# A change to a kernel

A Trainium2 kernel in raw Bass. Each change is traced through the code before it is run; then its result is given, and at the end why.

## The inputs

From the reference program:

~~~python
D_MODEL = 1024
BATCH = 1
SEQ = 512
DEPTH = 2
HEAD_DIM = 64
MEM_LEN = 256
NORM_EPS = 1e-6
Q_BLOCK = 128
NEG_INF = -1e30
FORCE_SCORE = 1e9
NSA_HEADS = 8
NSA_KV_HEADS = 2
NSA_GROUP = NSA_HEADS // NSA_KV_HEADS
NSA_CMP_LEN = 32
NSA_CMP_STRIDE = 16
NSA_SEL_LEN = 64
NSA_TOP_N = 8
NSA_WINDOW = 512
NSA_Q_BLOCK = 64
SWA_HEADS = 8
SWA_KV_HEADS = 2
SWA_GROUP = SWA_HEADS // SWA_KV_HEADS
SWA_WINDOW = 128
MLA_HEADS = 8
MLA_Q_RANK = 256
MLA_KV_RANK = 128
MLA_NOPE_DIM = 64
MLA_ROPE_DIM = 32
MLA_V_DIM = 64
ROPE_THETA = 10000.0
FOX_HEADS = 8
XA_HEADS = 4
N_BRANCH = 4
BRANCH_WIDTH = 512
D_FF = ((8 * D_MODEL + 3 * 256 - 1) // (3 * 256)) * 256
NSA_Q_COLS = NSA_HEADS * HEAD_DIM
NSA_KV_COLS = NSA_KV_HEADS * HEAD_DIM
SWA_Q_COLS = SWA_HEADS * HEAD_DIM
SWA_KV_COLS = SWA_KV_HEADS * HEAD_DIM
FOX_COLS = FOX_HEADS * HEAD_DIM
IN_COLS = sum(IN_SPLITS)
kernel_name = "hybrid_nsa_swa_mla_fox_gated_trunk"
~~~

The reference program's inputs, by name, type and shape:

~~~text
x: float32 [1, 512, 1024]
mem: float32 [1, 256, 1024]
positions: int32 [1, 512]
mix_norm_pre: float32 [2, 1024]
w_in: float32 [2, 1024, 4032]
nsa_cmp_w: float32 [2, 2, 32, 64, 64]
nsa_cmp_pe: float32 [2, 2, 32, 64]
swa_sinks: float32 [2, 8]
mla_q_norm: float32 [2, 256]
mla_w_q_up: float32 [2, 256, 768]
mla_kv_norm: float32 [2, 128]
mla_w_kv_up: float32 [2, 128, 1024]
fox_f_bias: float32 [2, 8]
w_branch: float32 [2, 4, 512, 1024]
w_gate: float32 [2, 4, 1024, 1024]
w_out: float32 [2, 1024, 1024]
mix_norm_post: float32 [2, 1024]
xa_norm_pre: float32 [2, 1024]
xa_mem_norm: float32 [2, 1024]
xa_w_q: float32 [2, 1024, 256]
xa_w_kv: float32 [2, 1024, 512]
xa_w_o: float32 [2, 256, 1024]
xa_norm_post: float32 [2, 1024]
ffn_norm_pre: float32 [2, 1024]
ffn_w_in: float32 [2, 1024, 5632]
ffn_w_out: float32 [2, 2816, 1024]
ffn_norm_post: float32 [2, 1024]
~~~

## The kernel

This version passes the check below. Parts that the changes do not touch are left out, as marked.

~~~python
import math
from contextlib import ExitStack
import concourse.bass as bass
import numpy as np
from concourse import mybir
from concourse.alu_op_type import AluOpType as ALU
F32 = mybir.dt.float32
F32R = mybir.dt.float32r
I32 = mybir.dt.int32
ACT = mybir.ActivationFunctionType
P = 128
S = 512
NT = S // P
D = 1024
KT = D // P
L = 2
M = 256
MT = M // P
EPS = 1e-6
HD = 64
H = 8
KVH = 2
XH = 4
CMP_LEN, CMP_STRIDE = 32, 16
NC = (S - CMP_LEN) // CMP_STRIDE + 1
NCP = NC + 1
WINDOW = 128
ROT = 32
QR, KVR = 256, 128
BW = 512
NB = 4
FF = ((8 * D + 3 * 256 - 1) // (3 * 256)) * 256
FK = FF // P
BIG = 1e30
NO_SINK = 3e38
CREDIT = 2
RING = 4
# ... lines 38 to 40 left out
R_F, R_G, R_R = 0, 32, 64
R_END = R_R + ROT
TURNED = slice(R_R, P)
def offsets(parts):
    at, out = 0, {}
    for name, n in parts:
        out[name] = at
        at += n
    return out, at
UNITS = [("misc", 1), ("nsa", 10), ("gate0", 8), ("swa", 6), ("br0", 4), ("gate1", 8), ("mla", 3), ("br1", 4),
         ("qup", 2), ("kvup", 2), ("gate2", 8), ("br2", 4), ("fox", 12), ("gate3", 8), ("br3", 4), ("wout", 8),
         ("xq", 2), ("xkv", 4), ("xo", 2), ("ffin", 2 * FK), ("ffout", 3 * KT)]
UB, NU = offsets(UNITS)
CHUNKS = [("misc", 1), ("nsa", 10), ("cmp", 2), ("gate0", 8), ("swa", 6), ("br0", 8), ("gate1", 8), ("mla", 3),
          ("br1", 8), ("qup", 8), ("kvup", 8), ("gate2", 8), ("br2", 8), ("fox", 12), ("gate3", 8), ("br3", 8),
          ("wout", 8), ("xq", 2), ("xkv", 4), ("xo", 8), ("ffin", 2 * FK), ("ffout", KT)]
CB, NCH = offsets(CHUNKS)
PASSES = [("cmp", 8), ("sel", 8), ("win", 8), ("swa", 8), ("mla", 8), ("fox", 8), ("xa", XH)]
HB, NHD = offsets(PASSES)
TURNS = [("v_cmp", 1), ("cmp", 32), ("v_sel", 1), ("sel", 32), ("v_win", 1), ("win", 32),
         ("v_swa", 1), ("swa", 32), ("v_mla", 4), ("mla", 32), ("v_fox", 4), ("fox", 32), ("v_xa", 2), ("xa", 16)]
TB, NTN = offsets(TURNS)
ITEMS = [("cmp", 4), ("sel", 4), ("win", 4), ("swa", 4), ("mla", 8), ("fox", 4), ("xa", 2)]
IB, NIT = offsets(ITEMS)
OUTS = [("nsa", 4), ("swa", 8), ("mla", 8), ("fox", 8), ("xa", XH)]
OB, NOUT = offsets(OUTS)
GROUPED = [("cmp", 1), ("sel", 1), ("win", 1), ("swa", 1)]
KGB, NKG = offsets(GROUPED)
NORMS = [("mix_pre", KT), ("mlaq", 2), ("mlakv", 1), ("mix_post", KT), ("xa_pre", KT), ("xa_post", KT),
         ("ffn_pre", KT), ("ffn_post", KT)]
SQB, NSQ = offsets(NORMS)
NB_OF = {name: i for i, (name, _) in enumerate(NORMS)}
NNORM = len(NORMS)
SPLITS = [("mix_pre", KT), ("mlaq", 2), ("mlakv", 1), ("merged", KT), ("xa_pre", KT), ("mem", KT), ("ffn_pre", KT),
          ("ffa", FK)]
SPB, NSP = offsets(SPLITS)
SPLIT_INS = [("mix_pre", KT), ("mlaq", 2), ("mlakv", 1), ("xa_pre", KT), ("mem", KT), ("ffn_pre", KT)]
SIB, NSI = offsets(SPLIT_INS)
assert NU % 2 == 0 and NCH % 2 == 0 and NTN % 2 == 0 and NHD % 2 == 0, (NU, NCH, NTN, NHD)
GAINS = [("mix_pre", KT), ("mix_post", KT), ("xa_pre", KT), ("mem", KT), ("xa_post", KT), ("ffn_pre", KT),
         ("ffn_post", KT), ("mlaq", QR // P), ("mlakv", KVR // P)]
GB, NG = offsets(GAINS)
PARTS = [("cmp", 2), ("br0", 4), ("br1", 4), ("qup", 6), ("kvup", 6), ("br2", 4), ("br3", 4), ("xo", 6)]
PTB, NPT = offsets(PARTS)
NMG = (NB - 1) * KT
RESIDS = [("mix_post", KT), ("xa_post", KT), ("ffn_post", KT)]
RB, NRS = offsets(RESIDS)
PJ_Q = 0
SWA_AT = [4, 5, 10, 15, 6, 7]
PJ_K = {"cmp": 4, "sel": 6, "win": 8, "swa": SWA_AT[4], "fox": 4, "xa": 2}
PJ_V = {"cmp": 5, "sel": 7, "win": 9, "swa": SWA_AT[5], "fox": 8, "xa": 4}
LATENT_AT = [8, 9, 11]
PJ_KV, PJ_N = 8, 16
TWO_PI = 2 * math.pi
MAGIC = 1.5 * 2.0 ** 23
def two_pi_parts():
    parts, rest = [], TWO_PI
    for _ in range(3):
        unit = 2.0 ** (math.floor(math.log2(rest)) - 6)
        parts.append(math.floor(rest / unit) * unit)
        rest -= parts[-1]
    return parts + [rest]
class Pass:
    def __init__(self, name, grouped=False, slopes=False, sink=False, gate=None, filler=(), heads=H):
        self.name, self.grouped, self.slopes, self.sink = name, grouped, slopes, sink
        self.gate, self.filler, self.heads = gate, filler, heads
        self.steps = NT * heads
        self.ahead = 12
        self.rate = -(-(24 * len(filler) - self.ahead) // self.steps) if filler else 0
    def done_at(self, n):
        return -(-(24 * (n + 1) - self.ahead) // self.rate) - 1
    def split_at(self, n):
        done = self.done_at(n - 1)
        return -1 if n == 0 else done + 1 + (2 - done) % 4 * (self.rate <= 6)
    def copied_at(self, n):
        done = self.done_at(n)
        return done + 1 + (3 - done) % 4 * (self.rate <= 6)
    def q_chunk(self, n):
        return SWA_AT[n] if self.name == "swa" else n
    def keys(self, i):
        if self.name == "cmp":
            return 0, NCP
        if self.name == "xa":
            return 0, M
        lo = max(i - 1, 0) if self.name == "swa" else 0
        return lo * P, (i + 1 - lo) * P
    def tiles(self, i):
        k0, w = self.keys(i)
        return (1, w) if w < P else (w // P, P)
    def slope(self, h):
        return 2.0 ** -(h + 1) if self.slopes else 1.0
    def item(self, h):
        if self.name == "mla":
            return h, h % 2, slice(0, P)
        return h // 2, (h // 2) % 2, slice(h % 2 * HD, (h % 2 + 1) * HD)
    def key_slot(self, h):
        return h // (H // KVH) if self.grouped else self.item(h)[1]
    def staged_at(self, n):
        span = self.steps // dict(ITEMS)[self.name]
        return 0 if n == 1 else span * (n - 1) + 1
def whole(name):
    return [(name, k) for k in range(dict(UNITS)[name])]
CMP = Pass("cmp", grouped=True, slopes=True, gate=0, filler=whole("gate0")[:5])
SEL = Pass("sel", grouped=True, slopes=True, gate=1, filler=whole("gate0")[5:] + whole("swa")[:2])
WIN = Pass("win", grouped=True, slopes=True, gate=2, filler=whole("swa")[2:])
SWA = Pass("swa", grouped=True, slopes=True, sink=True, filler=whole("gate1") + whole("mla"))
MLA = Pass("mla", filler=whole("gate2"))
FOX = Pass("fox", filler=whole("gate3"))
XA = Pass("xa", heads=XH)
def build(nc, x, mem, positions, mix_norm_pre, w_in, nsa_cmp_w, nsa_cmp_pe, swa_sinks, mla_q_norm, mla_w_q_up,
# ... lines 151 to 153 left out
    with ctx:
        def sb(name, shape, dt=F32, stack=ctx):
            return stack.enter_context(nc.sbuf_tensor(name, shape, dt))
        def sem(name):
            return ctx.enter_context(nc.semaphore(name))
        trunk = sb("trunk", [P, KT, S])
        w_f32 = sb("w_f32", [P, 2, 1024])
        w_hi = sb("w_hi", [P, 2, 1024], F32R)
        w_lo = sb("w_lo", [P, 2, 1024], F32R)
        h_hi = sb("h_hi", [P, KT, S], F32R)
        h_lo = sb("h_lo", [P, KT, S], F32R)
        wide = sb("wide", [P, KT, S])
        ring = sb("ring", [P, RING, S])
        work, squares = ring[:, 0:2, :], ring[:, 2:4, :]
        ident = sb("ident", [P, P])
        ones = sb("ones", [P, P])
        dist = sb("dist", [P, (NT * (NT + 1) // 2) * P])
        dist_swa = sb("dist_swa", [P, NT, 2 * P])
        dist_cmp = sb("dist_cmp", [P, NT, NCP])
        mask = sb("mask", [P, S])
        cos_sin = sb("cos_sin", [P, S])
        narrow = sb("narrow", [P, S])
        gains = sb("gains", [P, L * NG])
        cmp_pe = sb("cmp_pe", [P, L * 2 * CMP_LEN])
        f_bias = sb("f_bias", [H, L])
        head_sink = sb("head_sink", [P, L * H, 2])
        head_now = sb("head_now", [P, H, 2])
        evac_scale = sb("evac_scale", [P, 2, 12])
        pick = sb("pick", [P, H], F32R)
        with ExitStack() as norms:
            square_sum = sb("square_sum", [P, S], F32, norms)
        cum_rows = sb("cum_rows", [P, S], F32R)
        row_sees = sb("row_sees", [P, NT])
        gate_tanh = sb("gate_tanh", [P, NT, 3 * H])
        coef = sb("coef", [P, 3, NT, H])
        mean_sq = sb("mean_sq", [P, NT])
        rstd = sb("rstd", [P, NT])
        half_neg = sb("half_neg", [P, NT])
        zero = sb("zero", [P, 1])
        neg_max = sb("neg_max", [P, 4])
        row_sum = sb("row_sum", [P, 4])
        sink_exp = sb("sink_exp", [P, 4])
        whole_sum = sb("whole_sum", [P, 4])
        over_sum = sb("over_sum", [P, 4])
        kg32 = sb("kg32", [HD, KVH, NCP])
        x_spill = nc.dram_tensor("x_spill", (P, KT, S), F32, kind="Internal").ap()
        mem_hat = nc.dram_tensor("mem_hat", (P, KT, M), F32, kind="Internal").ap()
        acc = [ctx.enter_context(nc.psum_tensor(f"acc{k}", [P, S], F32)) for k in range(2)]
        scores = [ctx.enter_context(nc.psum_tensor(f"scores{k}", [P, S], F32)) for k in range(2)]
        turn = [ctx.enter_context(nc.psum_tensor(f"turn{k}", [P, S], F32)) for k in range(2)]
        o_acc = [ctx.enter_context(nc.psum_tensor(f"o_acc{k}", [P, S], F32)) for k in range(2)]
# ... lines 205 to 236 left out
        wide_flat = wide[:, :, :].rearrange("p a b -> p (a b)")
        x_tok = wide_flat.rearrange("p (t d) -> p t d", t=NT)
        block_w = [wide_flat.rearrange("p (l e) -> p l e", l=CMP_LEN), block_wv]
        block_in = [proj[:, c:c + 2, :].rearrange("p a b -> p (a b)").rearrange("p (l c) -> p l c", l=CMP_LEN)
                    for c in (14, 12)]
        m_f32 = wide_flat[:, 0:KT * M].rearrange("p (k m) -> p k m", k=KT)
        y_nsa = proj[:, 11:15, :]
        vc_feat = proj[:, 10, 0:NCP]
        logit, cum, exp_neg, softplus = (proj[0:H, 12 + n, :] for n in range(4))
        diag = squares[:, 0, :]
        SUMS, RBC = scores[0], scores[1]
        w_raw = [sem(f"w_raw{k}") for k in range(2)]
        misc_raw = sem("misc_raw")
        turned_raw = [sem(f"turned_raw{k}") for k in range(2)]
        w_high = sem("w_high")
        w_ready = sem("w_ready")
        w_used = sem("w_used")
        part_ready = sem("part_ready")
        acc_free = [sem(f"acc_free{k}") for k in range(2)]
# ... lines 256 to 268 left out
        divided = sem("divided")
        out_high = sem("out_high")
        nsa_out = sem("nsa_out")
        head_done = sem("head_done")
        squared = sem("squared")
        summed = sem("summed")
        ms_ready = sem("ms_ready")
        token_sums = sem("token_sums")
        rstd_ready = sem("rstd_ready")
        diag_ready = sem("diag_ready")
        rbc_ready = sem("rbc_ready")
        split_in = sem("split_in")
        split_high = sem("split_high")
        split_ready = sem("split_ready")
        scaled_out = sem("scaled_out")
        trunk_new = sem("trunk_new")
        merged = sem("merged")
        ng_turned = sem("ng_turned")
        ng_tanh = sem("ng_tanh")
# ... lines 288 to 319 left out
        def off(i):
            return i * (i + 1) // 2 * P
        def bias(ps, i):
            w = ps.keys(i)[1]
            if ps is CMP:
                return dist_cmp[:, i, :]
            if ps is SWA:
                return dist_swa[:, i, 0:w]
            if ps.slopes:
                return dist[:, off(i):off(i) + w]
            if ps is XA:
                return mask[:, 0:w]
            return mask[:, S - w:S]
        def raw_at(l, u, j):
            return l * (8 * NU) + j * 16 + 16 * (u // 2 + 1)
        def unit_at(l, u, j):
            return l * NU + 2 * j + u
        def free_at(l, c, q, j):
            return l * (NCH // 2) + q * j + (c // 2 + 1)
        def wait_apart(eng, signal, value):
            due = eng.to_reg(value)
            eng.wait_ge(s_const, 7)
            eng.wait_ge(signal, due)
        def wait_chunk_read(eng, l, name, c):
            c += CB[name]
            wait_apart(eng, acc_free[c % 2], free_at(l, c, 1, 0) + 1)
        def wait_chunk(eng, l, name, k, j, n):
            q = SHAPE[name.rstrip("0123")][0]
            if n == q - 1:
                eng.wait_ge(w_used, unit_at(l, UB[name] + k, j) + 3)
            else:
                eng.wait_ge(part_ready, l * NPT + (2 * (q - 1)) * j + (PTB[name] + k * (q - 1) + n + 1))
        def units(eng, name, body, first=0, count=None):
            n = (dict(UNITS)[name] if count is None else count)
            if n // 2 > 1:
                with eng.Fori(0, n // 2) as j:
                    body(first, j)
                    body(first + 1, j)
            elif n // 2 == 1:
                body(first, 0)
                body(first + 1, 0)
            if n % 2:
                body(first + n - 1, 0)
        SHAPE = {"misc": (1, KT, P), "nsa": (1, KT, P), "swa": (1, KT, P), "mla": (1, KT, P), "fox": (1, KT, P),
# ... lines 364 to 366 left out
        FF_UNITS = [8, 8, FK - 16]
# ... lines 368 to 383 left out
            def slot(u, kts, cols):
                return w_f32[:, u % 2, 0:kts * cols].rearrange("p (k n) -> p k n", k=kts)
            def load(l, name, k, j, src, kts, cols):
                u = UB[name] + k
                sp.wait_ge(w_ready, unit_at(l, u, j) + 1)
                sp.dma_start(slot(u, kts, cols), src).then_inc(w_raw[u % 2], 16)
# ... lines 390 to 400 left out
                def w_cols(view, name, c0):
                    def body(k, j):
                        load(l, name, k, j, view[:, :, bass.ds(c0 + k * P + j * (2 * P), P)], KT, P)
                    units(sp, name, body)
                def gate(b):
                    w_cols(gate_v[l, b], f"gate{b}", 0)
                def branch(b):
                    def body(k, j):
                        load(l, f"br{b}", k, j, branch_v[l, b, :, :, bass.ds(k * 256 + j * 512, 256)], BW // P, 256)
                    units(sp, f"br{b}", body)
# ... lines 411 to 454 left out
        def _(pool):
            pool.sem_inc(summed, CREDIT)
            pool.memset(w_f32[:, 0, :], 0.0).then_inc(s_slot, 1)
            with nc.allow_non_contiguous_dma(reason="small inputs"):
# ... lines 459 to 465 left out
                for h in range(KVH):
                    pool.dma_start(pe_rows[:, h * HD:(h + 1) * HD],
                                   nsa_cmp_pe.rearrange("l c n d -> (l c n) d")).then_inc(s_rows, 16)
                pool.dma_start(pos_int[:, 0:S], positions[0:1, :].to_broadcast([P, S])).then_inc(s_rows, 16)
                pool.dma_start(pos_int[:, S:S + NT], positions[0].rearrange("(t p) -> p t", p=P)).then_inc(s_rows, 16)
                pool.dma_start(f_bias[:, :], fox_f_bias.rearrange("l h -> h l")).then_inc(s_rows, 16)
                pool.dma_start(head_sink[:, :, 1],
                               swa_sinks.rearrange("(o l) h -> o (l h)", o=1).to_broadcast([P, L * H])).then_inc(s_rows, 16)
            pool.memset(ident[:, :], 0.0).then_inc(s_const, 1)
            pool.memset(mask[:, :], 0.0).then_inc(s_const, 1)
            pool.memset(row_sees[:, :], 1.0).then_inc(s_const, 1)
# ... lines 477 to 512 left out
                pool.affine_select(out=dist_swa[:, i, 0:w], in_=dist[:, off(i) + k0:off(i) + k0 + w],
                                   compare_op=ALU.is_gt, fill=BIG, base=WINDOW - i * P + k0, pattern=[[1, w]],
                                   channel_multiplier=-1).then_inc(s_masked, 1)
            pool.wait_ge(s_mem, 3)
            pool.tensor_tensor(mem_ms[:, 2, :], mem_ms[:, 1, :], half_neg[:, 0:MT], ALU.pow).then_inc(s_mem_rstd, 1)
            pool.wait_ge(s_mem, 3 + MT + KT)
            pool.dma_start(mem_hat, mem_t[:, :, :]).then_inc(s_mem_out, 16)
            pool.wait_ge(s_mem_out, 16)
            def power(l, name):
                for c in range(dict(NORMS)[name]):
                    sq = l * NSQ + (SQB[name] + c)
                    pool.wait_ge(squared, sq + 1)
                    if c == 0:
                        nc.gpsimd.tensor_tensor(square_sum[:, :], squares[:, 0, :], zero[:, 0:1].to_broadcast([P, S]),
                                                ALU.add).then_inc(summed, 1)
                    else:
                        pool.wait_ge(summed, sq + 2)
                        nc.gpsimd.tensor_tensor(square_sum[:, :], square_sum[:, :], squares[:, c % 2, :],
                                                ALU.add).then_inc(summed, 1)
                n = l * NNORM + NB_OF[name]
                wait_apart(pool, ms_ready, n + 1)
                pool.tensor_tensor(rstd[:, :], mean_sq[:, :], half_neg[:, :], ALU.pow).then_inc(rstd_ready, 1)
            with pool.Fori(0, L) as l:
                pool.wait_ge(s_act, KT)
# ... lines 537 to 558 left out
        def _(act):
            def split_high_part(l, u, j):
                act.wait_ge(w_raw[u % 2], raw_at(l, u, j))
                act.wait_ge(w_used, unit_at(l, u, j) + 1)
                nc.scalar.activation(w_hi[:, u % 2, :], w_f32[:, u % 2, :], ACT.Copy).then_inc(w_high, 1)
            def next_unit(l, name, k, j):
                split_high_part(l, UB[name] + k + 1, j)
            def evac(l, name, k, j, n, out_ap, in_ap=None, func=ACT.Copy, scale=1.0):
                q = SHAPE[name.rstrip("0123")][0]
                c = CB[name] + k * q + n
                wait_chunk(act, l, name, k, j, n)
                src = acc[c % 2][0:out_ap.shape[0], 0:out_ap.shape[-1]]
                nc.scalar.activation(out_ap, src, func, scale=scale).then_inc(acc_free[c % 2], 1)
            def project(l, name, to, scale=1.0, table=None):
                q = SHAPE[name][0]
                def body(k, j):
                    next_unit(l, name, k, j)
                    for n in range(q):
                        by = scale if table is None else evac_scale[:, table, bass.ds(2 * j + k, 1)]
                        evac(l, name, k, j, n, to(k * q + n, 2 * q * j), scale=by)
                units(act, name, body)
            def square_chunk(l, name, c, src, scale=1.0):
                sq = l * NSQ + SQB[name] + c
                act.wait_ge(summed, sq + (2 if c == 0 else 1))
                if c == 0:
                    act.wait_ge(rbc_ready, l * NNORM + (NB_OF[name] + 1))
                nc.scalar.activation(squares[:, c % 2, :], src, ACT.Square, scale=scale).then_inc(squared, 1)
            def split_chunk(l, name, c, dst, src):
                act.wait_ge(split_in, l * NSI + (SIB[name] + c + 1))
                nc.scalar.activation(dst, src, ACT.Copy).then_inc(split_high, 1)
            def norm_split(l, name, before):
                act.wait_ge(w_used, unit_at(l, UB[before], 0) + 2)
                for c in range(KT):
                    split_chunk(l, name, c, h_hi[:, c, :], work[:, c % 2, :])
            def turn_high_part(l, name, n, k, dst, src):
                t = l * NTN + n + (TB[name] + k)
                act.wait_ge(turned, t + 3)
                nc.scalar.activation(dst, src, ACT.Copy).then_inc(turn_high, 1)
            def value_turns(l, name, count, rows, tiles):
                for n in range(count):
                    bank = turn[(TB[name] + n) % 2]
                    turn_high_part(l, name, 0, n, v_hi[0:rows, 0:tiles, n * P:(n + 1) * P],
                                   bank[0:rows, 0:tiles * P].rearrange("p (t f) -> p t f", t=tiles))
# ... lines 602 to 607 left out
                def copy_filler(n):
                    name, k = ps.filler[n]
                    if name == "mla":
                        evac(l, name, k, 0, 0, proj[:, LATENT_AT[k], :])
                    elif name == "swa":
                        evac(l, name, k, 0, 0, proj[:, SWA_AT[k], :], scale=evac_scale[:, 0, k:k + 1])
                    else:
                        evac(l, name, k, 0, 0, wide[:, k, :], func=ACT.Tanh, scale=0.5)
                def split_group_keys():
                    if ps is CMP:
                        wait_chunk_read(act, l, "cmp", 0)
                    act.wait_ge(scored, st + 4 * NT)
                    for kv in range(KVH):
                        for half in range(2):
                            src = kg32[:, kv, :] if ps is CMP else proj[kv * HD:(kv + 1) * HD, key_chunk, :]
                            ins = nc.scalar.activation(k_hi[half * HD:(half + 1) * HD, kv, 0:keys], src, ACT.Copy)
                    ins.then_inc(kg_high, 1)
                def stage(n):
                    act.wait_ge(scored, st + (4 * NT + span * (n - 1)))
                    if ps is MLA:
                        nc.scalar.activation(k_hi[0:HD, n % 2, :], proj[0:HD, PJ_KV + n, :], ACT.Copy)
                        nc.scalar.activation(q_hi[:, n % 2, :], proj[:, n, :], ACT.Copy).then_inc(q_high, 1)
                    else:
                        if not ps.grouped:
                            nc.scalar.activation(k_hi[:, n % 2, 0:keys], buf[:, PJ_K[ps.name] + n, 0:keys], ACT.Copy)
                        nc.scalar.activation(q_hi[:, n % 2, :], buf[:, ps.q_chunk(n), :], ACT.Copy).then_inc(q_high, 1)
                def probabilities(s):
                    h, i = divmod(s, NT)
                    w = ps.keys(i)[1]
                    act.wait_ge(biased, st + (s + 3))
                    if ps.sink:
                        nc.scalar.activation(sink_exp[:, s % 4:s % 4 + 1], neg_max[:, s % 4:s % 4 + 1], ACT.Exp,
                                             bias=head_now[:, h, 1:2])
                    nc.scalar.activation(ring[:, s % RING, 0:w], ring[:, s % RING, 0:w], ACT.Exp,
                                         bias=neg_max[:, s % 4:s % 4 + 1], scale=-1.0,
                                         accum_out=row_sum[:, s % 4:s % 4 + 1]).then_inc(exped, 1)
                def high(s):
                    n, rows = ps.tiles(s % NT)
                    act.wait_ge(applied, st + (s + 1))
                    turn_high_part(l, ps.name, 0, s, p_hi[0:rows, s % 2, 0:n * P],
                                   turn[(TB[ps.name] + s) % 2][0:rows, 0:n * P])
                def out_high_part(h):
                    if ps is WIN:
                        if h % 2:
                            act.wait_ge(head_done, l * NHD + (HB[ps.name] + h + 3))
                            nc.scalar.activation(y_hi[:, h // 2, :], y_nsa[:, h // 2, :], ACT.Copy).then_inc(out_high, 1)
                    elif ps.gate is None:
                        act.wait_ge(applied, st + (4 * h + 6))
                        nc.scalar.activation(y_hi[h % 2 * HD:(h % 2 + 1) * HD, h // 2, :], o_acc[h % 2][0:HD, :],
                                             ACT.Copy).then_inc(out_high, 1)
# ... lines 658 to 679 left out
            def branch(l, b):
                if b == 1:
                    for k in range(4):
                        if k == 3:
                            act.wait_ge(turned_raw[0], l * 80 + 80)
                        next_unit(l, "br1", k, 0)
                else:
                    units(act, f"br{b}", lambda k, j: next_unit(l, f"br{b}", k, j))
            def out_chunk(l, name, k, j, n, scale, nm, c):
                ch = CB[name] + c
                wait_chunk(act, l, name, k, j, n)
                square_chunk(l, nm, c, acc[ch % 2][:, :], scale)
                nc.scalar.activation(wide[:, c, :], acc[ch % 2][:, :], ACT.Copy, scale=scale).then_inc(acc_free[ch % 2], 1)
# ... lines 693 to 777 left out
                def ff(j, last=False):
                    next_unit(l, "ffin", 0, j)
                    c = CB["ffin"]
                    wait_chunk(act, l, "ffin", 0, j, 0)
                    act.wait_ge(split_ready, l * NSP + j + SPB["ffa"])
                    nc.scalar.activation(work[:, 0, :], acc[c % 2][:, :], ACT.Tanh, scale=0.5).then_inc(ff_tanh, 1)
                    next_unit(l, "ffin", 1, j)
                    act.wait_ge(acc_free[(c + 1) % 2], free_at(l, c + 1, 1, j) + 1)
                    nc.scalar.activation(a_hi[:, bass.ds(j, 1), :], work[:, 0, :], ACT.Copy).then_inc(split_high, 1)
# ... lines 787 to 801 left out
        def _(pe):
# ... lines 803 to 807 left out
            def product(dst, lhs, rhs, n, count, last_sem=None, added=0):
                (lh, ll), (rh, rl) = lhs, rhs
                a, b = ((lh, rh), (lh, rl), (ll, rh))[n % 3]
                ins = nc.tensor.matmul(dst, a, b, start=(n == 0 and not added), stop=(n == count - 1))
                if last_sem is not None and n == count - 1:
                    ins.then_inc(last_sem, 1)
                return ins
            def weights(u, kts, cols, kt, c0, width):
                a = kt * cols + c0
                return w_hi[:, u % 2, a:a + width], w_lo[:, u % 2, a:a + width]
# ... lines 818 to 829 left out
                    product(acc[c % 2][0:width, 0:free], weights(u, kts, cols, r // 3, m * width, width), rhs(r // 3),
                            r, per, w_used if m == q - 1 else part_ready)
            def whole_unit(l, name, k, j, rhs, free=S):
                q, kts, _ = SHAPE[name.rstrip("0123")]
                unit_terms(l, name, k, j, 0, 3 * q * kts, rhs, free)
            def h_rhs(kt):
                return h_hi[:, kt, :], h_lo[:, kt, :]
            def y_rhs(kt):
                return y_hi[:, kt, :], y_lo[:, kt, :]
            def spread_rstd(l, name):
                n = dict(NORMS)[name]
                pe.wait_ge(summed, l * NSQ + (SQB[name] + n + 2))
                for i in range(NT):
                    ins = nc.tensor.matmul(SUMS[:, i:i + 1], square_sum[:, i * P:(i + 1) * P], ones[:, 0:1],
                                           start=True, stop=True)
                ins.then_inc(token_sums, 1)
                pe.wait_ge(diag_ready, l * NNORM + NB_OF[name] + 1)
                nc.tensor.matmul(RBC[:, :], ones[:, :], diag, start=True, stop=True).then_inc(rbc_ready, 1)
            def turn_bank(l, name, n, k):
                t = TB[name] + k
                if name in ("v_cmp", "v_mla"):
                    wait_apart(pe, turn_ready, l * NTN + n + (t + 1))
                else:
                    pe.wait_ge(turn_ready, l * NTN + n + (t + 1))
                return turn[t % 2]
            def value_turns(l, name, first, last, src, rows=P, tiles=NT):
                for n in range(first, last):
                    bank = turn_bank(l, name, 0, n)
                    for t in range(tiles):
                        ins = nc.tensor.transpose(bank[0:rows, t * P:(t + 1) * P], src(n, t), ident[:, :])
                    ins.then_inc(turned, 1)
            def attend(l, ps, values):
                st = l * (4 * NHD) + 4 * HB[ps.name]
                def filler_terms(n0, n1):
                    for n, (name, k) in enumerate(ps.filler):
                        a, b = max(n0 - 24 * n, 0), min(n1 - 24 * n, 24)
                        if a < b:
                            unit_terms(l, name, k, 0, a, b, h_rhs)
# ... lines 868 to 883 left out
                def turn_probs(s):
                    n, w = ps.tiles(s % NT)
                    bank = turn_bank(l, ps.name, 0, s)
                    pe.wait_ge(divided, st + (s + 1))
                    for t in range(n):
                        ins = nc.tensor.transpose(bank[0:w, t * P:(t + 1) * P], ring[:, s % RING, t * w:(t + 1) * w],
                                                  ident[:, :])
                    ins.then_inc(turned, 1)
# ... lines 892 to 917 left out
            def branch(l, b):
                if b == 0:
                    wait_apart(pe, nsa_out, l * 4 + 4)
                else:
                    wait_apart(pe, head_done, l * NHD + (HB[("swa", "mla", "fox")[b - 1]] + H + 2))
                units(pe, f"br{b}", lambda k, j: whole_unit(l, f"br{b}", k, j, y_rhs))
            def when_split(l, name, rhs):
                waited = set()
                def of_chunk(kt):
                    if kt not in waited:
                        pe.wait_ge(split_ready, l * NSP + (SPB[name] + kt + 1))
                    waited.add(kt)
                    return rhs(kt)
                return of_chunk
            def project(l, name, rhs=h_rhs, free=S, after=None):
                count = dict(UNITS)[name]
                if after is None:
                    units(pe, name, lambda k, j: whole_unit(l, name, k, j, rhs, free))
                    return
                whole_unit(l, name, 0, 0, when_split(l, after, rhs), free)
                if count > 1:
                    whole_unit(l, name, 1, 0, rhs, free)
                if count > 2:
                    with pe.Fori(0, count // 2 - 1) as j:
                        whole_unit(l, name, 2, j, rhs, free)
                        whole_unit(l, name, 3, j, rhs, free)
            def wait_split(l, name, n):
                wait_apart(pe, split_ready, l * NSP + SPB[name] + n)
# ... lines 946 to 995 left out
                def block_values(first, last):
                    for n in range(first, last):
                        bank = turn_bank(l, "v_cmp", 0, n)
                        nc.tensor.transpose(bank[0:NCP, 0:P], vc_feat, ident[:, :]).then_inc(turned, 1)
                def chunk_values(name, chunk, tiles=NT, buf=proj):
                    def turns(first, last):
                        value_turns(l, name, first, last, lambda n, t: buf[:, chunk + n, t * P:(t + 1) * P], tiles=tiles)
                    return turns
                def mla_values(first, last):
                    for n in range(first, last):
                        bank = turn_bank(l, "v_mla", 0, n)
                        for t in range(NT):
                            for e in range(2):
                                ins = nc.tensor.transpose(bank[:, t * P + e * HD:t * P + (e + 1) * HD],
                                                          proj[HD:P, PJ_KV + 2 * n + e, t * P:(t + 1) * P],
                                                          ident[HD:P, HD:P])
                        ins.then_inc(turned, 1)
# ... lines 1013 to 1076 left out
        def _(dve):
# ... lines 1078 to 1085 left out
            def split_rest(l, u, j):
                dve.wait_ge(w_high, unit_at(l, u, j) + 1)
                nc.vector.tensor_tensor(w_lo[:, u % 2, :], w_f32[:, u % 2, :], w_hi[:, u % 2, :].bitcast(F32),
                                        ALU.subtract).then_inc(w_ready, 1)
            def next_unit(l, name, k, j):
                split_rest(l, UB[name] + k + 1, j)
            def gain(l, name, c):
                return gains[:, bass.ds(l * NG + (GB[name] + c), 1)]
            def rstd_rows(l, name, width):
                n = dict(NORMS)[name]
                dve.wait_ge(token_sums, l * NNORM + NB_OF[name] + 1)
                nc.vector.tensor_scalar(mean_sq[:, :], SUMS[:, 0:NT], 1.0 / width, EPS, ALU.mult,
                                        ALU.add).then_inc(ms_ready, 1)
                dve.wait_ge(rstd_ready, l * NNORM + NB_OF[name] + 1)
                nc.vector.tensor_tensor(diag.rearrange("p (t c) -> p t c", t=NT),
                                        ident[:, :].unsqueeze(1).to_broadcast([P, NT, P]),
                                        rstd[:, :].unsqueeze(2).to_broadcast([P, NT, P]), ALU.mult).then_inc(diag_ready, 1)
                dve.wait_ge(rbc_ready, l * NNORM + (NB_OF[name] + 2))
            def rest_of_chunk(l, name, c, dst, src, high):
                dve.wait_ge(split_high, l * NSP + (SPB[name] + c + 1))
                nc.vector.tensor_tensor(dst, src, high.bitcast(F32), ALU.subtract).then_inc(split_ready, 1)
            def norm(l, name, width, src, hi, lo):
                n = dict(NORMS)[name]
                rstd_rows(l, name, width)
                for c in range(n + 1):
                    if c < n:
                        if c > 1:
                            dve.wait_ge(split_ready, l * NSP + (SPB[name] + c - 1))
                        nc.vector.scalar_tensor_tensor(work[:, c % 2, :], src(c), gain(l, name, c), RBC[:, :], ALU.mult,
                                                       ALU.mult).then_inc(split_in, 1)
                    if c > 0:
                        rest_of_chunk(l, name, c - 1, lo(c - 1), work[:, (c - 1) % 2, :], hi(c - 1))
            def h_norm(l, name):
                norm(l, name, D, lambda c: trunk[:, c, :], lambda c: h_hi[:, c, :], lambda c: h_lo[:, c, :])
            def add_to_trunk(l, name, phase):
                rstd_rows(l, name, D)
                wait_chunk_read(dve, l, phase, KT - 1)
                for c in range(KT + 1):
                    at = l * NRS + (RB[name] + c)
                    if c < KT:
                        if c > 1:
                            dve.wait_ge(trunk_new, at)
                        nc.vector.scalar_tensor_tensor(work[:, c % 2, :], wide[:, c, :], gain(l, name, c), RBC[:, :],
                                                       ALU.mult, ALU.mult).then_inc(scaled_out, 1)
                    if c > 0:
                        dve.wait_ge(scaled_out, at)
                        nc.vector.tensor_tensor(trunk[:, c - 1, :], trunk[:, c - 1, :], work[:, (c - 1) % 2, :],
                                                ALU.add).then_inc(trunk_new, 1)
            def turn_rest(l, name, n, k, dst, bank, high):
                t = l * NTN + n + (TB[name] + k)
                dve.wait_ge(turn_high, t + 1)
                nc.vector.tensor_tensor(dst, bank, high.bitcast(F32), ALU.subtract).then_inc(turn_ready, 1)
            def value_turns(l, name, count, rows, tiles):
                for n in range(count):
                    bank = turn[(TB[name] + n) % 2][0:rows, 0:tiles * P].rearrange("p (t f) -> p t f", t=tiles)
                    at = (slice(0, rows), slice(0, tiles), slice(n * P, (n + 1) * P))
                    turn_rest(l, name, 0, n, v_lo[at], bank, v_hi[at])
            def attend(l, ps, values, key_chunk=None):
# ... lines 1144 to 1147 left out
                def split_group_keys():
                    dve.wait_ge(kg_high, l * NKG + (KGB[ps.name] + 1))
                    own = [slice(0, HD) if ps is CMP else slice(kv * HD, (kv + 1) * HD) for kv in range(KVH)]
                    for kv in range(KVH):
                        src = kg32[:, kv, :] if ps is CMP else proj[own[kv], key_chunk, :]
                        ins = nc.vector.tensor_tensor(k_lo[own[kv], kv, 0:keys], src,
                                                      k_hi[own[kv], kv, 0:keys].bitcast(F32), ALU.subtract)
                    ins.then_inc(kg_low, 1)
                    dve.wait_ge(kg_low, l * NKG + (KGB[ps.name] + 1))
                    for kv in range(KVH):
                        other = slice(HD, P) if own[kv].start == 0 else slice(0, HD)
                        nc.vector.tensor_copy(k_lo[other, kv, 0:keys], k_lo[own[kv], kv, 0:keys].bitcast(F32))
                def stage(n):
                    dve.wait_ge(q_high, l * NIT + (IB[ps.name] + n + 1))
                    if ps is MLA:
                        nc.vector.tensor_tensor(k_lo[0:HD, n % 2, :], proj[0:HD, PJ_KV + n, :],
                                                k_hi[0:HD, n % 2, :].bitcast(F32), ALU.subtract)
                    elif not ps.grouped:
                        nc.vector.tensor_tensor(k_lo[:, n % 2, 0:keys], buf[:, PJ_K[ps.name] + n, 0:keys],
                                                k_hi[:, n % 2, 0:keys].bitcast(F32), ALU.subtract)
                    nc.vector.tensor_tensor(q_lo[:, n % 2, :], buf[:, ps.q_chunk(n), :], q_hi[:, n % 2, :].bitcast(F32),
                                            ALU.subtract).then_inc(qk_ready, 1)
                def bias_scores(s):
                    h, i = divmod(s, NT)
                    w = ps.keys(i)[1]
                    dve.wait_ge(turned, l * NTN + (TB[ps.name] + max(s - RING + CREDIT, 0) + 1))
                    due = dve.to_reg(st + (4 * NT + s + 1))
                    dve.wait_ge(s_masked, 3 * NT)
                    dve.wait_ge(scored, due)
                    nc.vector.tensor_tensor_reduce(
                        ring[:, s % RING, 0:w], scores[s % 2][:, 0:w], bias(ps, i), ps.slope(h),
                        head_now[:, h, 0:1] if ps.sink else NO_SINK, ALU.add, ALU.min,
                        neg_max[:, s % 4:s % 4 + 1]).then_inc(biased, 1)
# ... lines 1181 to 1213 left out
                def nsa_rest(c):
                    dve.wait_ge(out_high, l * NOUT + (OB["nsa"] + c + 1))
                    nc.vector.tensor_tensor(y_lo[:, c, :], y_nsa[:, c, :], y_hi[:, c, :].bitcast(F32),
                                            ALU.subtract).then_inc(nsa_out, 1)
                if ps.grouped:
                    split_group_keys()
# ... lines 1220 to 1244 left out
            def branch(l, b):
                def body(k, j):
                    next_unit(l, f"br{b}", k, j)
                    for n in range(2):
# ... lines 1249 to 1256 left out
                        nc.vector.scalar_tensor_tensor(dst, wide[:, bass.ds(i, 1), :], 1.0, acc[c % 2][:, :], ALU.add,
                                                       ALU.mult).then_inc(acc_free[c % 2], 1)
                        if b > 0:
                            dve.wait_ge(acc_free[c % 2], free_at(l, c, 2, j) + 1)
                            m = trunk[:, bass.ds(i, 1), :]
                            nc.vector.tensor_tensor(m, m, dst, ALU.add).then_inc(merged, 1)
                units(dve, f"br{b}", body)
            def project(l, name):
                units(dve, name, lambda k, j: next_unit(l, name, k, j))
            def rotate_key(l):
                at = l * 12 + 1
                dve.wait_ge(s_table, 1)
                wait_apart(dve, rope, at)
                nc.vector.tensor_tensor(work[TURNED, 0, :], narrow[TURNED, :], cos_sin[TURNED, :],
                                        ALU.mult).then_inc(rope, 1)
                dve.wait_ge(rope, at + 1)
                nc.vector.tensor_copy(work[R_R:R_END, 1, :], work[R_END:P, 0, :]).then_inc(rope, 1)
                dve.wait_ge(rope, at + 2)
                nc.vector.tensor_tensor(narrow[R_R:R_END, :], work[R_R:R_END, 0, :], work[R_R:R_END, 1, :],
                                        ALU.add).then_inc(rope, 1)
                dve.wait_ge(rope, at + 3)
                nc.vector.tensor_copy(narrow[R_END:P, :], narrow[R_R:R_END, :]).then_inc(rope, 1)
            def rotated_queries(l):
                for k in range(2):
                    next_unit(l, "qup", k, 0)
                    for n in range(4):
                        c = 4 * k + n
                        wait_chunk(dve, l, "qup", k, 0, n)
                        nc.vector.scalar_tensor_tensor(proj[TURNED, c, :], acc[(CB["qup"] + c) % 2][TURNED, :],
                                                       -(HD + ROT) ** -0.5, cos_sin[TURNED, :], ALU.mult,
                                                       ALU.mult).then_inc(rope, 1)
            dve.wait_ge(s_rows, 16 * (2 * len(GAINS) + KVH + 4))
            nc.vector.tensor_copy(pos_row[:, :], pos_int[:, :]).then_inc(s_dve, 1)
            dve.wait_ge(s_pe, 1)
            nc.vector.tensor_copy(gains[:, :], turn[0][:, 0:L * NG]).then_inc(s_dve, 1)
            nc.vector.tensor_copy(cmp_pe[:, :], turn[0][:, P:P + L * 2 * CMP_LEN]).then_inc(s_dve, 1)
            dve.wait_ge(s_angle, 1)
            r = slice(R_R, R_END)
            nc.vector.tensor_copy(ang[r, 0, :], scores[0][r, :]).then_inc(s_dve, 1)
            dve.wait_ge(s_const, 7)
            nc.vector.tensor_scalar(head_sink[:, :, 0], head_sink[:, :, 1], -1.0, None, ALU.mult)
            for b in range(0, P, 32):
                nc.vector.tensor_copy(pick[b:b + H, :], ident[b:b + H, b:b + H])
            for i in range(NT):
                w = (i + 1) * P
                pc = pos_row[:, S + i:S + i + 1]
                far, far_cmp = dist[:, off(i):off(i) + w], dist_cmp[:, i, 0:NC]
                nc.vector.tensor_scalar(far, pos_row[:, 0:w], pc, None, ALU.subtract).then_inc(s_far, 1)
                nc.vector.tensor_scalar(far_cmp, pos_row[:, CMP_LEN - 1:S:CMP_STRIDE], pc, None,
                                        ALU.subtract).then_inc(s_far, 1)
                dve.wait_ge(s_far, 2 * i + 1)
                nc.vector.scalar_tensor_tensor(far, far, -1.0, far, ALU.mult, ALU.max).then_inc(s_dist, 1)
                dve.wait_ge(s_far, 2 * i + 2)
                nc.vector.scalar_tensor_tensor(far_cmp, far_cmp, -1.0, far_cmp, ALU.mult, ALU.max).then_inc(s_dist, 1)
            dve.wait_ge(s_in, 32)
            for t in range(MT):
# ... lines 1313 to 1317 left out
            dve.wait_ge(s_mem, 2)
            nc.vector.tensor_scalar(mem_ms[:, 1, :], mem_ms[:, 0, :], 1.0 / D, EPS, ALU.mult, ALU.add).then_inc(s_mem, 1)
            dve.wait_ge(s_mem_rstd, 1)
            for t in range(MT):
                nc.vector.tensor_scalar(mem_in[:, t, :], mem_in[:, t, :], mem_ms[:, 2, t:t + 1], None,
                                        ALU.mult).then_inc(s_mem, 1)
            for c in range(KT):
                dve.wait_ge(s_mem_turned, c + 1)
# ... lines 1326 to 1328 left out
            for many in (4096.0, 1.0):
                dve.wait_ge(s_dve, n)
                nc.vector.tensor_scalar(t, a, 1.0 / (TWO_PI * many), MAGIC, ALU.mult, ALU.add).then_inc(s_dve, 1)
                dve.wait_ge(s_dve, n + 1)
                nc.vector.tensor_scalar(t, t, MAGIC, None, ALU.subtract).then_inc(s_dve, 1)
                n += 2
                for part in two_pi_parts():
                    dve.wait_ge(s_dve, n)
                    nc.vector.scalar_tensor_tensor(a, t, -part * many, a, ALU.mult, ALU.add).then_inc(s_dve, 1)
                    n += 1
            dve.wait_ge(s_dve, n)
            nc.vector.tensor_scalar(a, a, 3.1415925, -3.1415925, ALU.min, ALU.max).then_inc(s_dve, 1)
            dve.wait_ge(s_dve, n + 1)
            nc.vector.scalar_tensor_tensor(t, a, -1.0, a, ALU.mult, ALU.max).then_inc(s_dve, 1)
            dve.wait_ge(s_dve, n + 2)
            nc.vector.tensor_scalar(t, t, -1.0, math.pi / 2, ALU.mult, ALU.add).then_inc(s_reduced, 1)
            with dve.Fori(0, L) as l:
                split_rest(l, 0, 0)
# ... lines 1347 to 1362 left out
                for cv in range(2):
# ... lines 1364 to 1371 left out
                    else:
                        nc.vector.tensor_scalar(vc_feat[:, 0:NC], acc[c % 2][:, 0:NC], acc[c % 2][:, NC:NCP], None,
                                                ALU.add).then_inc(acc_free[c % 2], 1)
                dve.wait_ge(ng_tanh, l + 1)
                for h in range(3):
# ... lines 1377 to 1379 left out
                nc.vector.tensor_tensor(coef[:, 0, :, :], coef[:, 0, :, :],
                                        row_sees[:, :].unsqueeze(2).to_broadcast([P, NT, H]), ALU.mult).then_inc(ng_coef, 1)
                attend(l, CMP, ("v_cmp", 1, NCP, 1))
                attend(l, SEL, ("v_sel", 1, P, NT), PJ_K["sel"])
# ... lines 1384 to 1464 left out
_INS = ["x", "mem", "positions", "mix_norm_pre", "w_in", "nsa_cmp_w", "nsa_cmp_pe", "swa_sinks", "mla_q_norm",
# ... lines 1466 to 1468 left out
def kernel(**inputs):
# ... lines 1470 to 1473 left out
    for name in _INS:
        a = np.ascontiguousarray(inputs[name])
        arrays[f"in_{name}_dram"] = a
        args.append(nc.dram_tensor(f"in_{name}_dram", a.shape, mybir.dt.from_np(a.dtype), kind="ExternalInput").ap())
    args.append(nc.dram_tensor("out_dram", (1, S, D), F32, kind="ExternalOutput").ap())
# ... lines 1479 to 1482 left out
~~~

## The check

Each version is built for the chip and then run in the instruction-level simulator with its race detector on. The run must end, and the outputs must be finite and agree with the reference within bounds. A version can fail by a data race, a semaphore race, a deadlock, NaN or inf, wrong values, a read of memory that it has not written, or a refusal by the build. The simulator fills memory that was never written with NaN and refuses most reads of bytes that still belong to an earlier tile. The race detector takes semaphore waits and drains, with what follows from them, as order. Queue order serves between TensorE's matmuls and transposes, except in the row-tile case below; on another engine it does not order a compute instruction's write after an earlier compute instruction's read, whatever the distance. It also counts as data races, when nothing orders them, two engines on one PSUM bank and 32-partition quadrant, reads included; two matmuls from different row tiles of one tiling mode into one bank and quadrant; and two Pool instructions in which different Q7 cores both read or both write the same 16 partitions, the cores being counted from each operand's start partition. A wait on an engine's compute instruction covers its earlier compute instructions. Most reads of SBUF or PSUM bytes last written under another tensor's name are refused, padding included.

## Change 1, to the kernel above

~~~diff
--- before.py
+++ after.py
@@ -71,6 +71,7 @@
 SQB, NSQ = offsets(NORMS)
 NB_OF = {name: i for i, (name, _) in enumerate(NORMS)}
 NNORM = len(NORMS)
+PART_OF = {name: i for i, name in enumerate(name for name, n in NORMS if n > 1)}
 SPLITS = [("mix_pre", KT), ("mlaq", 2), ("mlakv", 1), ("merged", KT), ("xa_pre", KT), ("mem", KT), ("ffn_pre", KT),
           ("ffa", FK)]
 SPB, NSP = offsets(SPLITS)
@@ -166,6 +167,7 @@
         ring = sb("ring", [P, RING, S])
         work, squares = ring[:, 0:2, :], ring[:, 2:4, :]
         ident = sb("ident", [P, P])
+        ident_r = sb("ident_r", [P, P], F32R)
         ones = sb("ones", [P, P])
         dist = sb("dist", [P, (NT * (NT + 1) // 2) * P])
         dist_swa = sb("dist_swa", [P, NT, 2 * P])
@@ -187,7 +189,10 @@
         gate_tanh = sb("gate_tanh", [P, NT, 3 * H])
         coef = sb("coef", [P, 3, NT, H])
         mean_sq = sb("mean_sq", [P, NT])
+        mean_part = sb("mean_part", [P, NT])
         rstd = sb("rstd", [P, NT])
+        rstd_hi = sb("rstd_hi", [P, NT], F32R)
+        rstd_lo = sb("rstd_lo", [P, NT], F32R)
         half_neg = sb("half_neg", [P, NT])
         zero = sb("zero", [P, 1])
         neg_max = sb("neg_max", [P, 4])
@@ -243,7 +248,7 @@
         y_nsa = proj[:, 11:15, :]
         vc_feat = proj[:, 10, 0:NCP]
         logit, cum, exp_neg, softplus = (proj[0:H, 12 + n, :] for n in range(4))
-        diag = squares[:, 0, :]
+        PART_SUMS = turn[0]
         SUMS, RBC = scores[0], scores[1]
         w_raw = [sem(f"w_raw{k}") for k in range(2)]
         misc_raw = sem("misc_raw")
@@ -275,7 +280,10 @@
         ms_ready = sem("ms_ready")
         token_sums = sem("token_sums")
         rstd_ready = sem("rstd_ready")
-        diag_ready = sem("diag_ready")
+        part_sums = sem("part_sums")
+        mean_parted = sem("mean_parted")
+        rstd_high = sem("rstd_high")
+        rstd_split = sem("rstd_split")
         rbc_ready = sem("rbc_ready")
         split_in = sem("split_in")
         split_high = sem("split_high")
@@ -519,7 +527,8 @@
             pool.dma_start(mem_hat, mem_t[:, :, :]).then_inc(s_mem_out, 16)
             pool.wait_ge(s_mem_out, 16)
             def power(l, name):
-                for c in range(dict(NORMS)[name]):
+                many = dict(NORMS)[name]
+                for c in range(many - 1 if many == KT else 0):
                     sq = l * NSQ + (SQB[name] + c)
                     pool.wait_ge(squared, sq + 1)
                     if c == 0:
@@ -836,15 +845,28 @@
                 return h_hi[:, kt, :], h_lo[:, kt, :]
             def y_rhs(kt):
                 return y_hi[:, kt, :], y_lo[:, kt, :]
+            def token_columns(bank, src, sem_):
+                for i in range(NT):
+                    ins = nc.tensor.matmul(bank[:, i:i + 1], src[:, i * P:(i + 1) * P], ones[:, 0:1],
+                                           start=True, stop=True)
+                ins.then_inc(sem_, 1)
             def spread_rstd(l, name):
                 n = dict(NORMS)[name]
-                pe.wait_ge(summed, l * NSQ + (SQB[name] + n + 2))
+                at = l * NSQ + (SQB[name] + n)
+                if n == KT:
+                    pe.wait_ge(summed, at + 1)
+                    token_columns(PART_SUMS, square_sum, part_sums)
+                elif n == 2:
+                    pe.wait_ge(squared, at - 1)
+                    token_columns(PART_SUMS, squares[:, 0, :], part_sums)
+                pe.wait_ge(squared, at)
+                token_columns(SUMS, squares[:, (n - 1) % 2, :], token_sums)
+                pe.wait_ge(rstd_split, l * NNORM + NB_OF[name] + 1)
                 for i in range(NT):
-                    ins = nc.tensor.matmul(SUMS[:, i:i + 1], square_sum[:, i * P:(i + 1) * P], ones[:, 0:1],
-                                           start=True, stop=True)
-                ins.then_inc(token_sums, 1)
-                pe.wait_ge(diag_ready, l * NNORM + NB_OF[name] + 1)
-                nc.tensor.matmul(RBC[:, :], ones[:, :], diag, start=True, stop=True).then_inc(rbc_ready, 1)
+                    for m, part in enumerate((rstd_hi, rstd_lo)):
+                        ins = nc.tensor.matmul(RBC[:, i * P:(i + 1) * P], part[:, i:i + 1].to_broadcast([P, P]),
+                                               ident_r[:, :], start=(m == 0), stop=(m == 1))
+                ins.then_inc(rbc_ready, 1)
             def turn_bank(l, name, n, k):
                 t = TB[name] + k
                 if name in ("v_cmp", "v_mla"):
@@ -1093,14 +1115,28 @@
                 return gains[:, bass.ds(l * NG + (GB[name] + c), 1)]
             def rstd_rows(l, name, width):
                 n = dict(NORMS)[name]
-                dve.wait_ge(token_sums, l * NNORM + NB_OF[name] + 1)
-                nc.vector.tensor_scalar(mean_sq[:, :], SUMS[:, 0:NT], 1.0 / width, EPS, ALU.mult,
-                                        ALU.add).then_inc(ms_ready, 1)
-                dve.wait_ge(rstd_ready, l * NNORM + NB_OF[name] + 1)
-                nc.vector.tensor_tensor(diag.rearrange("p (t c) -> p t c", t=NT),
-                                        ident[:, :].unsqueeze(1).to_broadcast([P, NT, P]),
-                                        rstd[:, :].unsqueeze(2).to_broadcast([P, NT, P]), ALU.mult).then_inc(diag_ready, 1)
-                dve.wait_ge(rbc_ready, l * NNORM + (NB_OF[name] + 2))
+                at = l * NNORM + NB_OF[name] + 1
+                if n > 1:
+                    dve.wait_ge(part_sums, l * (NNORM - 1) + PART_OF[name] + 1)
+                    nc.vector.tensor_scalar(mean_part[:, :], PART_SUMS[:, 0:NT], 1.0 / width, EPS, ALU.mult,
+                                            ALU.add).then_inc(mean_parted, 1)
+                    if n < KT:
+                        dve.sem_inc(summed, 1)
+                dve.wait_ge(token_sums, at)
+                if n > 1:
+                    dve.wait_ge(mean_parted, l * (NNORM - 1) + PART_OF[name] + 1)
+                    nc.vector.scalar_tensor_tensor(mean_sq[:, :], SUMS[:, 0:NT], 1.0 / width, mean_part[:, :], ALU.mult,
+                                                   ALU.add).then_inc(ms_ready, 1)
+                else:
+                    nc.vector.tensor_scalar(mean_sq[:, :], SUMS[:, 0:NT], 1.0 / width, EPS, ALU.mult,
+                                            ALU.add).then_inc(ms_ready, 1)
+                dve.sem_inc(summed, 1)
+                dve.wait_ge(rstd_ready, at)
+                nc.vector.tensor_copy(rstd_hi[:, :], rstd[:, :]).then_inc(rstd_high, 1)
+                dve.wait_ge(rstd_high, at)
+                nc.vector.tensor_tensor(rstd_lo[:, :], rstd[:, :], rstd_hi[:, :].bitcast(F32),
+                                        ALU.subtract).then_inc(rstd_split, 1)
+                dve.wait_ge(rbc_ready, at + 1)
             def rest_of_chunk(l, name, c, dst, src, high):
                 dve.wait_ge(split_high, l * NSP + (SPB[name] + c + 1))
                 nc.vector.tensor_tensor(dst, src, high.bitcast(F32), ALU.subtract).then_inc(split_ready, 1)
@@ -1295,6 +1331,7 @@
             nc.vector.tensor_copy(ang[r, 0, :], scores[0][r, :]).then_inc(s_dve, 1)
             dve.wait_ge(s_const, 7)
             nc.vector.tensor_scalar(head_sink[:, :, 0], head_sink[:, :, 1], -1.0, None, ALU.mult)
+            nc.vector.tensor_copy(ident_r[:, :], ident[:, :])
             for b in range(0, P, 32):
                 nc.vector.tensor_copy(pick[b:b + H, :], ident[b:b + H, b:b + H])
             for i in range(NT):
~~~

### Trace

1. The hunks, in order.
- `PART_OF` numbers the norms with n > 1: mix_pre 0, mlaq 1, mix_post 2, xa_pre 3, xa_post 4, ffn_pre 5, ffn_post 6.
- New SBUF: `ident_r` [128,128] F32R, `mean_part` [128,4], `rstd_hi` and `rstd_lo` [128,4] F32R.
- `diag` goes; `PART_SUMS = turn[0]` is a new use of that bank.
- Semaphore `diag_ready` goes; `part_sums`, `mean_parted`, `rstd_high`, `rstd_split` arrive.
- Pool `power` sums 7 chunks for n = 8 and none for n = 2 or 1.
- PE `spread_rstd` sums tokens in two parts and builds RBC by eight F32R matmuls.
- DVE `rstd_rows` reads both parts, increments `summed`, and splits rstd.
- DVE setup fills `ident_r`.

2. Does `summed` still total n per norm? It starts at CREDIT = 2. For n = 8 Pool gives 7 and `dve.sem_inc(summed, 1)` gives 1. For n = 2 the DVE gives one under `if n < KT` and one after. For n = 1 it gives one. The totals 8, 2, 1 match SQB, and NSQ = 8+2+1+5*8 = 51 per layer.

3. Values by hand, mix_pre with l = 0, base 0. ACT chunk 0 needs 2 (the credit), chunk 1 needs 2, chunk 2 needs 3 (Pool has read chunk 0), chunk 7 needs 8, which means six Pool adds, so chunk 5 in the same slot has been read. Pool chunk 3 waits 5 = 2+3; chunk 6 waits 8 and leaves 9. PE has `at` = 8 and waits `at + 1` = 9. It then waits `squared` 8 and reads squares[1], chunk 7. The DVE makes it 10. mlaq (base 8) chunk 0 waits 10. Chunk 1 waits `sq + 1` = 10. PE waits squared 9, then 10, reading squares[0], then squares[1]. The DVE brings summed to 12. mlakv (base 10) waits 12, and PE reads squares[0] at squared 11. mix_post starts at base 11 and waits 13. With l = 1 everything shifts by 51.

4. Can two engines' increments of `summed` meet one wait? The DVE increment of an n = 8 norm follows token_sums, which follows PE's wait for Pool's seventh add. Pool's first add of the next norm needs `squared`, which ACT raises only after `sq + 2`, so after the DVE's last increment. Value 11 inside mlaq has no waiter in the printed lines. The increments form one chain.

5. Is an increment by the DVE sequencer too early? `sem_inc` need not wait for the preceding vector op to complete. What it releases is the squares slots, whose reader is PE, and the DVE has already waited on `part_sums` or `token_sums`, raised by PE's last matmul. It never has to prove that `mean_part` or `mean_sq` was written; `mean_parted` and `ms_ready` do that.

6. Buffers of the squares. PE's last read of squares precedes token_sums. ACT's next chunk 0 also waits `rbc_ready`, and DVE writes to ring slots 2 and 3 come after the DVE's own wait. Pool's read of chunk 6 is covered through summed 9. `square_sum` is next written after `squared` of the next n = 8 norm, downstream of token_sums. It shares its bytes with `cum_rows`, since the stack `norms` closes before that allocation. Pool now writes it in fewer norms, and each time chunk 0 rewrites the whole tensor before any read. The lines that write `cum_rows` are left out, but the change adds no write there.

7. Is turn[0] free when PE writes PART_SUMS? At l = 0, DVE setup copies gains and cmp_pe out of turn[0]. Pool waits `s_mem` 3+MT+KT, a later DVE count, before its loop; PE waits on Pool's sums; so those DVE reads are covered, mem's too. ACT's earlier instructions are covered through `squared`. At mlaq the turns so far end at 131: turn 130 used bank 0. Its readers are ACT's `turn_high_part` and DVE's `turn_rest`, which raises turn_ready after turn_high. The body of apply is left out, but p_lo is one of its operands. In addition the squares of mlaq come from ACT after its work in SWA, and mlaq's latents are evacuated inside that pass. The printed lines show no other bank-0 reader at that point. At mix_post, turn 202 is the last in bank 0 and wout and br3 lie between; at xa_post it is turn 220.

8. Can the next turn overwrite PART_SUMS before the DVE reads it? PE waits `rstd_split` of the same norm before going on, and that DVE instruction follows the read, with a wait on `mean_parted` between. Transposes into turn[0] come later on PE. No simultaneous bank access: while the DVE reads turn[0], PE writes scores[0].

9. SUMS and RBC. RBC in scores[1] is written after rstd_split, a DVE instruction later than every earlier DVE read of that bank.

10. Same-engine hazards on the DVE. `mean_part` is written again after the earlier norm's rstd_ready, which needs its ms_ready. It is read after `mean_parted`: counts 1 to 7, then 8 to 14, with l*(NNORM-1) = 7. `mean_sq` is rewritten after Pool's rstd_ready. `rstd_hi` is read by PE and the DVE before rbc_ready, awaited at `at + 1`, equal to the old NB_OF + 2. The subtraction waits `rstd_high`. Pool rewrites `rstd` only after ms_ready, later than the DVE's two reads.

11. Do the eight matmuls give rstd in every partition? The stationary operand is rstd[k] for all 128 columns, the moving one the identity, so out[m,n] = rstd[n]. For i = 0, m = 0 starts, m = 1 adds; i = 1 starts again and clears the bank's bits. The Trainium skill's PSUM page says only bits are cleared, not data, so the finished columns 0 to 127 survive, and every pair is closed before the next begins. hi + lo restores rstd to well within bounds.

12. Values: part = sum/width + EPS, then SUMS/width + part. EPS enters once. Seven chunks plus the eighth make the whole.

13. Operands: `rstd_hi`, `rstd_lo` and `ident_r` are written as F32R by DVE ops, as `pick` and `w_lo` are. The scalar_tensor_tensor has one PSUM input only. The stationary step of 0 lies along the free dimension, partitions stepping normally; the skill's fast-load range for column steps includes 0. It does not say more about a broadcast F32R stationary operand. `ident_r` is written after `s_const` 7, and PE reads it after rstd_split.

14. Deadlock? The DVE now waits part_sums, which needs only Pool's seventh sum or one square, before token_sums. ACT's last squares need summed 8 at most, given by Pool alone. PE needs rstd_split, which needs Pool's pow, which needs ms_ready. No cycle. The new tensors hold 560 bytes per partition, and the total cannot be formed since allocations are left out.

15. Weighing: no fault has followed. The riskiest new access is PE's write of PART_SUMS in turn[0]; it is closed before by the waits of PE on turned probabilities and on Pool, and after by `pe.wait_ge(rstd_split, ...)`. Next comes the broadcast stationary operand, with only a builder rule unseen. The forecast is that the version will pass.

Verdict before the run: it passes the check (chance of passing: 82 in 100).

### Result

The version passed the check. It also gave the right result on a Trainium2 chip.

## Why change 1 passed

A near version failed with a data race:

~~~text
PsumBankConflict: PSUM bank conflict (core 0): DVE READ(scores0) and the earlier PE WRITE(scores0) both use PSUM bank 2, partitions 0-31, and nothing orders them: the earlier instruction is PE instruction #59 and engine DVE is only synchronized with PE instructions through #55.
Prior Instruction I-5060 :  PE Matmult out=[dt.float32@scores0_set+3:[[512, 128], [1, 1]]] in=[dt.float32@ones_set:[[128, 128], [1, 1]], dt.float32@ring_set+1920:[[2048, 128], [1, 128]]] start_tensor_calc=True stop_tensor_calc=True tile_size=(128, 128) tile_position=(0, 0)  update:S[token_sums]++1
[cut]
~~~

From that version to this one:

~~~diff
--- before.py
+++ after.py
@@ -249,4 +249,5 @@
         vc_feat = proj[:, 10, 0:NCP]
         logit, cum, exp_neg, softplus = (proj[0:H, 12 + n, :] for n in range(4))
+        PART_SUMS = turn[0]
         SUMS, RBC = scores[0], scores[1]
         w_raw = [sem(f"w_raw{k}") for k in range(2)]
@@ -845,7 +846,7 @@
             def y_rhs(kt):
                 return y_hi[:, kt, :], y_lo[:, kt, :]
-            def token_columns(first, src, sem_):
+            def token_columns(bank, src, sem_):
                 for i in range(NT):
-                    ins = nc.tensor.matmul(SUMS[:, first + i:first + i + 1], src[:, i * P:(i + 1) * P], ones[:, 0:1],
+                    ins = nc.tensor.matmul(bank[:, i:i + 1], src[:, i * P:(i + 1) * P], ones[:, 0:1],
                                            start=True, stop=True)
                 ins.then_inc(sem_, 1)
@@ -855,10 +856,10 @@
                 if n == KT:
                     pe.wait_ge(summed, at + 1)
-                    token_columns(NT, square_sum, part_sums)
+                    token_columns(PART_SUMS, square_sum, part_sums)
                 elif n == 2:
                     pe.wait_ge(squared, at - 1)
-                    token_columns(NT, squares[:, 0, :], part_sums)
+                    token_columns(PART_SUMS, squares[:, 0, :], part_sums)
                 pe.wait_ge(squared, at)
-                token_columns(0, squares[:, (n - 1) % 2, :], token_sums)
+                token_columns(SUMS, squares[:, (n - 1) % 2, :], token_sums)
                 pe.wait_ge(rstd_split, l * NNORM + NB_OF[name] + 1)
                 for i in range(NT):
@@ -1118,5 +1119,5 @@
                 if n > 1:
                     dve.wait_ge(part_sums, l * (NNORM - 1) + PART_OF[name] + 1)
-                    nc.vector.tensor_scalar(mean_part[:, :], SUMS[:, NT:2 * NT], 1.0 / width, EPS, ALU.mult,
+                    nc.vector.tensor_scalar(mean_part[:, :], PART_SUMS[:, 0:NT], 1.0 / width, EPS, ALU.mult,
                                             ALU.add).then_inc(mean_parted, 1)
                     if n < KT:
~~~

The easiest place to break was the overlap this change introduces. The DVE reads the part sums as soon as `part_sums` arrives, and PE may then already be writing the last chunk's sums. `PART_SUMS = turn[0]` keeps those accesses in different PSUM banks from `SUMS`, which is `scores[0]`.

The near version put both in scores0. Its `token_columns(NT, ...)` wrote columns 4 to 7 and raised `part_sums`, and the DVE read `SUMS[:, NT:2 * NT]`. Meanwhile `token_columns(0, ...)` wrote columns 0 to 3. The message shows the last of those writes: scores0 column 3, from ring offset 1920, which is slot 3, token 384, updating `token_sums`. The DVE was synchronised only through PE #55, and the write is #59. The four matmuls after #55 match that token_sums group. The DVE's other read in `rstd_rows`, of `SUMS[:, 0:NT]`, waits for `token_sums`, which this very matmul raises, so the unordered read is the `mean_part` one.

Disjoint columns do not help. The rule, from the stated check and the PSUM skill page, is that two engines must not touch one bank and 32-partition quadrant unordered, reads included. In the passing code, turn[0] is written again by PE only after `rstd_split`, which follows the DVE's read. Before this change the DVE's one read waited `token_sums` for all matmuls.

The trace in hindsight. Step 8 decided it: "while the DVE reads turn[0], PE writes scores[0]". Step 15 names the right access but credits only the waits around it, not the separate bank.

Step 14 is false in "need summed 8 at most, given by Pool alone". That fits mix_pre at l = 0 only. Chunk 7 of mix_post waits 11 + 7 + 1 = 19, and by then the DVE has supplied 1 + 2 + 1 = 4 of the increments. No cycle follows, since those come from norms already ended.

Step 7 rests on left-out lines: the body of apply, "p_lo is one of its operands", and the order of calls around mlaq. The result settles those turn[0] doubts, and the build and chip run settle step 13's broadcast F32R stationary operand.

To carry over. When one PSUM reduction is divided so that another engine reads the first part while TensorE still writes the second, check that the parts lie in different banks or different 32-partition quadrants (or are ordered by a wait); different columns of one bank do not separate them.
